# A change to a kernel

A Trainium2 kernel in raw Bass. Each change is traced through the code before it is run; then its result is given, and at the end why.

## The inputs

From the reference program:

~~~python
D_MODEL = 1024
BATCH = 1
SEQ = 512
DEPTH = 1
A_WIDTH = 256
A_GROUPS = 4
A_GDIM = A_WIDTH // A_GROUPS
CHUNK = 128
B_WIDTH = 256
POOL_WINDOWS = (2, 4, 8, 16)
B_GROUPS = len(POOL_WINDOWS)
B_GDIM = B_WIDTH // B_GROUPS
C_HEADS = 4
C_HEAD_DIM = 64
C_VDIM = 2 * C_HEAD_DIM
C_QK_WIDTH = C_HEADS * 2 * C_HEAD_DIM
C_V_WIDTH = C_HEADS * C_VDIM
Q_BLOCK = 128
N_BUCKETS = 32
MAX_EXACT = 16
MAX_DISTANCE = 128
IN_COLS = 2 * A_WIDTH + B_WIDTH + 2 * C_QK_WIDTH + C_V_WIDTH
N_BRANCH = 3
D_FF = 2816
CONV_WIDTH = 3
EPS = 1e-6
MEM_LEN = 256
A_HEADS = 8
A_HEAD_DIM = 64
A_WIDTH_2 = A_HEADS * A_HEAD_DIM
MOBA_BLOCK = 256
MOBA_TOPK = 3
G_HEADS = 4
G_WIDTH = D_MODEL - A_WIDTH_2
G_HEAD_V = G_WIDTH // G_HEADS
G_KEY_WIDTH = G_WIDTH // 2
G_HEAD_K = G_KEY_WIDTH // G_HEADS
G_GATE_RANK = 16
G_GATE_NORM = 16.0
G_CHUNK = 64
MIX_WIDTH = A_WIDTH_2 + G_WIDTH
IN_SPLITS = (A_WIDTH_2, A_WIDTH_2, A_WIDTH_2, G_KEY_WIDTH, G_KEY_WIDTH, G_WIDTH, G_GATE_RANK, G_WIDTH)
X_HEADS = 4
def setup_inputs(seed=0):
    out = dict(first_inputs(seed))
    for name, value in second_inputs(seed + 1).items():
        if name != "x":
            out[name + "_2"] = value
    return out
def setup_inputs(seed=0):
    import zlib
    import numpy as np
    out = dict(_drawn_inputs(seed))
    spreads = {}
    factors = {'b_gate': 8.0,
     'sgu_ln_g': 3.821,
     'sgu_ln_b': 8.0,
     'sgu_b': 2.968,
     'diff_lam': 6.582,
     'conv_b': 8.0,
     'b_gate_2': 2.76,
     'g_norm_2': 3.052,
     'norm_xattn_2': 8.0,
     'norm_mem_2': 7.251,
     'norm_mlp_2': 5.9}
    for name, (base, spread) in spreads.items():
        noise = np.random.default_rng([zlib.crc32(name.encode()), seed]).standard_normal(out[name].shape)
        drawn = base * np.exp(spread * noise) if base else spread * noise
        out[name] = jnp.asarray(drawn.astype(out[name].dtype))
    for name, factor in factors.items():
        out[name] = (out[name] * factor).astype(out[name].dtype)
    return out
~~~

## The kernel

This version passes the check below. Parts that the changes do not touch are left out, as marked.

~~~python
import math
import numpy as np
import concourse.bass as bass
from concourse import mybir
F32 = mybir.dt.float32
F32R = mybir.dt.float32r
U32 = mybir.dt.uint32
ALU = mybir.AluOpType
ACT = mybir.ActivationFunctionType
AX_X = mybir.AxisListType.X
P = 128
D = 1024
KT = D // P
T = 512
TT = T // P
RING = 4
AHEAD = 3
FF1 = 2816
FT1 = FF1 // P
DOWN1 = (8, 7, 7)
NB = 32
HEADS = 12
LINE = 640
NEG = -1.0e30
LAM_INIT = 0.8 - 0.6 * math.exp(0.0)
P_U, P_VA, P_POOL, P_Q, P_K, P_V, P_GATE, P_PROJ, P_WOUT, P_UP, P_DOWN = 0, 2, 4, 6, 10, 14, 18, 42, 50, 58, 102
P_END1 = P_DOWN + 3 * KT
(P_QA, P_KA, P_VA2, P_PAIRS, P_GLR, P_VG, P_XV, P_WOUT2, P_XQ, P_XO, P_UP_A, P_DOWN_A, P_UP_B, P_DOWN_B,
 P_END) = (P_END1 + n for n in (0, 4, 8, 12, 28, 29, 33, 41, 49, 57, 65, 81, 97, 113, 129))
E_U, E_VA, E_POOL, E_Q, E_K, E_V, E_GATE, E_PROJ, E_WOUT, E_UP, E_DOWN = 0, 2, 4, 6, 10, 14, 18, 42, 66, 74, 118
E_END1 = E_DOWN + KT
(E_QA, E_KA, E_VA2, E_PAIRS, E_GLR, E_VG, E_XV, E_WOUT2, E_XQ, E_XO, E_UP_A, E_DOWN_A, E_UP_B, E_DOWN_B,
 E_END) = (E_END1 + n for n in (0, 4, 8, 12, 28, 29, 33, 37, 45, 53, 61, 77, 85, 101, 109))
M = 256
MT = M // P
FF2 = 4096
# ... lines 37 to 43 stand in the diff
def _vec_columns():
    at = 0
    for name, n in (("attn_norm_g", 8), ("b_gate", 24), ("ffn_norm_g", 8), ("conv0", 22), ("conv1", 22),
                    ("conv2", 22), ("conv_b", 22), ("final_norm_g", 8), ("subln", 1), ("pool_scale", 2),
                    ("norm_mix", 8), ("b_gate2", 2), ("g_norm", 1), ("norm_xattn", 8), ("norm_mem", 8),
                    ("norm_mlp", 8), ("norm_final", 8)):
        VEC[name] = at
        at += n
    return at
NVEC = _vec_columns()
class Panel:
    def __init__(self, first, step=0, i=0):
        self.first, self.step, self.i = first, step, i
        self.slot = first % RING
        self.index = first + step * i if step else first
        self.round = first // RING + 1 + (step // RING) * i if step else first // RING + 1
    def plus(self, n):
        return Panel(self.first + n, self.step, self.i)
class Steps:
    def __init__(self, eng, sem):
        self.eng, self.sem, self.n, self.per, self.i = eng, sem, 0, 0, 0
    def enter(self, i, per):
        self.i, self.per, self.start = i, per, self.n
    def leave(self, count):
        assert self.n - self.start == self.per, (self.n - self.start, self.per)
# ... lines 69 to 85 left out
def semaphores(nc):
# ... lines 87 to 89 left out
    (s.panel_done, s.lo_ready, s.hi_ready, s.evac) = named(
        "panel_done lo_ready hi_ready evac")
# ... lines 92 to 145 left out
    (s.og_evac, s.og_squared, s.gcol_done, s.gmean_ready) = named(
        "og_evac og_squared gcol_done gmean_ready")
    (s.gpow_done, s.grow_done, s.og_normed) = named(
        "gpow_done grow_done og_normed")
    (s.y_hi, s.y_ready, s.xq_hi, s.xq_ready) = named(
        "y_hi y_ready xq_hi xq_ready")
# ... lines 152 to 189 left out
def place(nc):
    b = Names()
    base = (nc.sbuf_base + 31) // 32 * 32
    def at(name, offset, shape, dt=F32):
# ... lines 194 to 199 left out
    b.x = nxt("x", [KT, T])
    b.hh = nxt("hh", [KT, T], F32R)
    b.hl = nxt("hl", [KT, T], F32R)
    b.stage = nxt("stage", [RING, D])
    b.wh = nxt("wh", [RING, D], F32R)
    b.wl = nxt("wl", [RING, D], F32R)
# ... lines 206 to 265 left out
    b.mem = at("mem", R(60), [KT, M])
    b.oa = at("oa", R(60), [4, T])
    b.zg = at("zg", R(68), [4, T])
    b.rg = at("rg", R(76), [4, T])
    b.memh = at("memh", R(84), [KT, M], F32R)
    b.meml = at("meml", R(92), [KT, M], F32R)
    b.kx = at("kx", R(100), [KT, M])
# ... lines 273 to 281 left out
    b.masks = at("masks", R(26), [len(LEVELS) + 1, P])
    b.gsq = at("gsq", 16 * KB, [4, T])
# ... lines 284 to 293 left out
    b.yh2 = at("yh2", R(68), [KT, T], F32R)
    b.yl2 = at("yl2", R(84), [KT, T], F32R)
# ... lines 296 to 304 left out
    b.oxh = at("oxh", R(28), [KT, T], F32R)
    b.oxl = at("oxl", R(52), [KT, T], F32R)
    b.ah2 = at("ah2", R(0), [FH, T], F32R)
    b.al2 = at("al2", R(32), [FH, T], F32R)
    b.ps = nc.alloc_psum_tensor("ps", [P, 8, 512], F32)
    b.ident = b.consts[:, 0, :]
    b.ones = b.consts[:, 1, :]
# ... lines 312 to 314 left out
    b.expo = sm[:, 8:24]
# ... lines 316 to 331 left out
    b.gmean = b.small2[:, 32:48]
    b.grs = b.small2[:, 48:64]
    return b
def f32(ap):
    return ap.bitcast(F32)
def col(b, name, k):
    at = VEC[name]
    return b.vec[:, bass.ds(at + k, 1)] if not isinstance(k, int) else b.vec[:, at + k:at + k + 1]
def sync_program(nc, sp, s, b, dram, scratch, out):
# ... lines 341 to 358 left out
    for k in range(KT):
        sp.wait_ge(s.final_scaled, k + 1)
        sp.dma_start(out[P * k:P * k + P, :], b.x[:, k, :]).then_inc(s.out_done, 16)
    sp.wait_ge(s.out_done, 16 * KT)
def scalar_program(nc, act, s, b, dram, scratch, line_dram):
# ... lines 364 to 370 left out
    def hi(p):
# ... lines 372 to 374 left out
        if p.first >= RING:
            act.wait_ge(s.panel_done, p.index - RING + 1)
        A(b.wh[:, p.slot, :], b.stage[:, p.slot, :], ACT.Copy).then_inc(s.hi_ready, 1)
# ... lines 378 to 383 left out
    def x_square(k, half):
        AR(b.tmp[:, half, :], b.x[:, k, :], ACT.Square).then_inc(s.x_squared, 1)
# ... lines 386 to 389 left out
    A(b.mx[:, 0:1], b.expo[:, 0:1], ACT.Copy)
    hi(Panel(0))
    act.wait_ge(s.vec_in, 16)
    for k in range(KT):
# ... lines 394 to 398 left out
    for k in range(KT):
# ... lines 400 to 431 left out
    def gate(g, half, dst, evac):
        act.wait_ge(s.evac, evac + 1)
        bias = b.half_bg[:, g:g + 1] if isinstance(g, int) else b.half_bg[:, bass.ds(g, 1)]
        AR(dst, b.tmp[:, half, :], ACT.Tanh, bias=bias, scale=0.5).then_inc(s.gated, 1)
# ... lines 436 to 536 left out
def vector_program(nc, dve, s, b):
    V = nc.vector
# ... lines 539 to 541 left out
    def lo(p):
        if isinstance(p.index, int) and p.index >= P_END:
            return
        dve.wait_ge(s.hi_ready, p.index + 1)
        V.tensor_tensor(b.wl[:, p.slot, :], b.stage[:, p.slot, :], f32(b.wh[:, p.slot, :]),
                        ALU.subtract).then_inc(s.lo_ready, 1)
    def evac_row(p, e, dst, slot):
        dve.wait_ge(s.panel_done, p.index + 1)
        V.tensor_tensor(dst, b.ps[:, slot, :], b.rrow[:], ALU.mult).then_inc(s.evac, 1)
    def x_rest(k, name, count):
        dve.wait_ge(s.x_hi, count)
        scale = b.gg[:, bass.ds(k, 1)] if name == "gg" else col(b, name, k)
        V.scalar_tensor_tensor(b.hl[:, k, :], b.x[:, k, :], scale, f32(b.hh[:, k, :]),
                               ALU.mult, ALU.subtract).then_inc(s.h_ready, 1)
    def x_sum(half, count, sums):
        dve.wait_ge(s.x_squared, count)
        dve.wait_ge(s.sums, sums)
        V.tensor_tensor(b.sumsq[:], b.sumsq[:], b.tmp[:, half, :], ALU.add).then_inc(s.sums, 1)
    def mean(n, width=D, eps=1e-6):
        dve.wait_ge(s.col_done, n)
        V.tensor_scalar(b.mean, b.ps[:, 7, 0:4], 1.0 / width, eps, ALU.mult, ALU.add).then_inc(s.mean_ready, 1)
    st.mark(V.memset(b.expo, -0.5))
# ... lines 564 to 566 left out
    lo(Panel(0))
    dve.wait_ge(s.vec_in, 16)
    for k in range(KT):
# ... lines 570 to 572 left out
        if k in (1, 3, 5):
            lo(Panel((k + 1) // 2))
    for k in range(KT):
# ... lines 576 to 584 left out
    V.tensor_reduce(b.lam_d, prod, AX_X, ALU.add).then_inc(s.lam_dots, 1)
# ... lines 586 to 590 left out
    lo(Panel(P_U + RING))
    evac_row(Panel(P_U + 1), E_U + 1, b.u[:, 1, :], 1)
    lo(Panel(P_U + 1 + RING))
    lo(Panel(P_VA + RING))
    dve.wait_ge(s.panel_done, P_VA + 2)
    for t in range(TT):
        ins = V.tensor_scalar(b.va[:, t, :], b.ps[:, 2 + t // 2, 256 * (t % 2):256 * (t % 2) + 256],
                              b.rs[:, t:t + 1], None, ALU.mult)
        if t % 2:
            ins.then_inc(s.evac, 1)
    lo(Panel(P_VA + 1 + RING))
    evac_row(Panel(P_POOL), E_POOL, b.xb[:, 0, 16:], 0)
    lo(Panel(P_POOL + RING))
# ... lines 604 to 608 left out
    V.tensor_scalar(b.ln_var, var[:, :, 1], 1e-5, None, ALU.add).then_inc(s.ln_mean, 1)
    evac_row(Panel(P_POOL + 1), E_POOL + 1, b.xb[:, 1, 16:], 1)
    lo(Panel(P_POOL + 1 + RING))
    dve.wait_ge(s.ln_pow, 1)
    for t in range(TT):
        st.mark(V.tensor_scalar(b.va[:, t, :], b.va[:, t, :], b.ln_mv[:, 2 * t:2 * t + 1], b.ln_rs[:, t:t + 1],
                                ALU.subtract, ALU.mult))
# ... lines 616 to 618 left out
    V.tensor_tensor(b.va[:], b.va[:], b.early[:, 512:768].unsqueeze(1).to_broadcast([P, TT, 256]),
                    ALU.add).then_inc(s.v_normed, 1)
    def wsum(dst, src, shift, parts):
        st.link(V.tensor_tensor(dst[parts, 16:], src[parts, 16:], src[parts, 16 - shift:16 + T - shift], ALU.add))
# ... lines 623 to 630 left out
    V.tensor_tensor(b.pool[:, 0, :], b.pool[:, 0, :], x0[:, 16:], ALU.subtract).then_inc(s.pooled, 1)
# ... lines 632 to 638 left out
    V.tensor_tensor(b.pool[:, 1, :], b.pool[:, 1, :], x1[:, 16:], ALU.subtract).then_inc(s.pooled, 1)
    dve.wait_ge(s.lam_exps, 1)
    st.link(V.tensor_tensor(b.nlam, b.lam_e[:, 1:2], b.lam_e[:, 0:1], ALU.subtract))
    st.link(V.tensor_scalar(b.nlam, b.nlam, -LAM_INIT, None, ALU.add))
    with dve.Fori(0, 2) as i:
        for u in range(RING):
            e = E_Q + u
            evac_row(Panel(P_Q + u, RING, i), e, b.qk[:, 4 * i + u, :], e % 4)
            lo(Panel(P_Q + u + RING, RING, i))
    for f in range(2):
# ... lines 649 to 651 left out
        st.link(V.tensor_tensor(y.rearrange("p (c t) -> p c t", c=TT),
                                b.ps[:, 4 + f, :].rearrange("p (c t) -> p c t", c=TT),
                                b.early[:, P * f:P * f + P].unsqueeze(1).to_broadcast([P, TT, P]), ALU.add))
# ... lines 655 to 659 left out
    for u in range(3):
        dve.wait_ge(s.panel_done, P_V + u + 1)
        lo(Panel(P_V + u + RING))
    for t in range(TT):
        if t < TT - 1:
            dve.wait_ge(s.v_done, t + 1)
        else:
            dve.wait_ge(s.panel_done, P_V + 4)
        V.tensor_scalar(b.v[:, t, :], bank(E_V + t), b.rs[:, t:t + 1], None, ALU.mult).then_inc(s.evac, 1)
    lo(Panel(P_V + 3 + RING))
    def gate(p, g, half, slot):
# ... lines 671 to 673 left out
        evac_row(p, 0, b.tmp[:, half, :], slot)
    def score_pair(i, qb, before, biases):
        w = P * (qb + 1)
        for c in range(2):
# ... lines 678 to 680 left out
            V.tensor_tensor_reduce(b.s[:, c, pairs_offset(qb):pairs_offset(qb + 1)],
                                   b.ps[:, 4 + 2 * (qb % 2) + c, 0:w], biases[c][:, (TT - 1 - qb) * P:T], 1.0, -3.0e38,
                                   ALU.add, ALU.max, b.mx[:, n:n + 1]).then_inc(s.scored, 1)
# ... lines 684 to 686 left out
    with dve.Fori(0, 4) as i:
        st.enter(i, HEAD_STEPS)
        dve.wait_ge(s.qk_hi, 2 * i + 2)
        V.scalar_tensor_tensor(b.ql[:], b.qk[:, i, :], 0.125, f32(b.qh[:]), ALU.mult, ALU.subtract)
        V.tensor_tensor(b.kl[:], b.qk[:, 4 + i, :], f32(b.kh[:]), ALU.subtract).then_inc(s.qk_ready, 1)
        dve.wait_ge(s.v_hi, i + 1)
        V.tensor_tensor(b.vl[:], b.v[:, :, bass.ds(P * i, P)], f32(b.vh[:]), ALU.subtract).then_inc(s.v_ready, 1)
        for u in range(4):
# ... lines 695 to 700 left out
            if u not in (1, 2):
                lo(Panel(P_GATE + u + RING, RING, i))
# ... lines 703 to 705 left out
            if u == 1:
# ... lines 707 to 713 left out
                for qb in range(TT):
                    c0 = b.s[:, 0, pairs_offset(qb):pairs_offset(qb + 1)]
                    c1 = b.s[:, 1, pairs_offset(qb):pairs_offset(qb + 1)]
                    V.scalar_tensor_tensor(c0, c1, b.rec[:, 4 + qb:5 + qb], c0, ALU.mult,
                                           ALU.add).then_inc(s.blended, 1)
                lo(Panel(P_GATE + u + RING, RING, i))
            if u == 2:
                for kb in range(TT):
                    if kb == 2:
                        lo(Panel(P_GATE + u + RING, RING, i))
# ... lines 724 to 726 left out
                    V.tensor_tensor(b.tl[:, at:at + w], b.ps[:, 5 + kb % 2, 0:w], f32(b.th[:, at:at + w]),
                                    ALU.subtract).then_inc(s.turned_ready, 1)
# ... lines 729 to 732 left out
    for u in range(8):
        gate(Panel(P_GATE + 16 + u), 16 + u, u % 2, (E_GATE + 16 + u) % 4)
        lo(Panel(P_GATE + 16 + u + RING))
        if u == 1:
            dve.wait_ge(s.ocol_done, 4)
            V.tensor_scalar(b.omean, b.ps[:, 7, 0:16], 1.0 / P, 1e-5, ALU.mult, ALU.add).then_inc(s.omean_ready, 1)
            for k in range(4):
                dve.wait_ge(s.yab_hi, k + 1)
                V.tensor_tensor(b.yabl[:, k, :], b.yab[:, k, :], f32(b.yabh[:, k, :]),
                                ALU.subtract).then_inc(s.yab_ready, 1)
# ... lines 743 to 746 left out
        if 3 <= u < 7:
# ... lines 748 to 750 left out
            V.scalar_tensor_tensor(b.ycl[:, h, :], b.o[:, h, :], b.subln, f32(b.ych[:, h, :]),
                                   ALU.mult, ALU.subtract).then_inc(s.yc_ready, 1)
    with dve.Fori(0, 2) as i:
        st.enter(i, 4)
        for u in range(4):
# ... lines 756 to 758 left out
            dve.wait_ge(s.panel_done, p.index + 1)
            def branch(r, gates, dst):
                V.scalar_tensor_tensor(dst, gates, 1.0, b.ps[:, 4 * (u % 2) + r, :], ALU.add,
# ... lines 762 to 766 left out
            st.link(V.tensor_tensor(b.tmp[:, 0, :], b.tmp[:, 0, :], b.tmp[:, 1, :], ALU.add))
            dve.wait_ge(s.evac, E_PROJ + 12 * i + 3 * u + 3)
            V.tensor_tensor(b.tmp[:, 0, :], b.tmp[:, 0, :], b.sumsq[:], ALU.add).then_inc(s.m_summed, 1)
            lo(Panel(P_PROJ + u + RING, RING, i))
            dve.wait_ge(s.m_hi, j + 1)
            dve.wait_ge(s.m_summed, j + 1)
            V.scalar_tensor_tensor(b.ml[:, j, :], b.tmp[:, 0, :], 0.5, f32(b.mh[:, j, :]), ALU.mult,
                                   ALU.subtract).then_inc(s.m_ready, 1)
            dve.wait_ge(s.m_ready, j + 1)
    st.leave(2)
    def residual_loop(p0, e0, name, norm):
        V.memset(b.sumsq[:], 0.0).then_inc(s.sums, 1)
        with dve.Fori(0, 2) as i:
            for u in range(4):
                k = 4 * i + u
                p = Panel(p0 + u, RING, i)
                dve.wait_ge(s.panel_done, p.index + 1)
                V.tensor_tensor(b.x[:, k, :], b.x[:, k, :], b.ps[:, (e0 + u) % 4, :], ALU.add).then_inc(s.evac, 1)
                lo(p.plus(RING))
# ... lines 786 to 793 left out
    with dve.Fori(0, FT1 // 2) as i:
        st.enter(i, 2)
        for a in range(2):
# ... lines 797 to 801 left out
            lo(gate_p.plus(RING))
            dve.wait_ge(s.tapped, j + 1)
            dve.wait_ge(s.evac, E_UP + 4 * i + 2 * a + 1)
            st.link(V.scalar_tensor_tensor(b.cb[:, a, :], b.gb[:, a, 1:T + 1], col(b, "conv1", j), b.cb[:, a, :],
                                           ALU.mult, ALU.add))
            V.scalar_tensor_tensor(b.cb[:, a, :], b.gb[:, a, 0:T], col(b, "conv0", j), b.cb[:, a, :],
                                   ALU.mult, ALU.add).then_inc(s.conved, 1)
            evac_row(up_p, 0, b.tmp[:, a, :], (E_UP + 2 * a + 1) % 4)
            lo(up_p.plus(RING))
# ... lines 811 to 818 left out
    with dve.Fori(0, 2) as i:
        for c in range(4):
            k = 4 * i + c
            for m in range(3):
                p = Panel(P_DOWN + 3 * c + m, 12, i)
                dve.wait_ge(s.panel_done, p.index + 1)
                if m == 2:
                    V.tensor_tensor(b.x[:, k, :], b.x[:, k, :], b.ps[:, (E_DOWN + c) % 4, :],
                                    ALU.add).then_inc(s.evac, 1)
                lo(p.plus(RING))
# ... lines 829 to 833 left out
            V.tensor_tensor(b.sum2[:], b.sum2[:], b.sq2[:, c % 2, :], ALU.add).then_inc(s.sums2, 1)
    block2_vector(nc, dve, s, b, st, lo, evac_row, mean, x_rest, x_sum, residual_loop,
                  score_pair)
def act_rest(nc, dve, s, b, j, half):
    dve.wait_ge(s.act_hi, j + 1)
    dve.wait_ge(s.acted, j + 1)
    nc.vector.tensor_tensor(b.al[:, j, :], b.tmp[:, half, :], f32(b.ah[:, j, :]),
                            ALU.subtract).then_inc(s.act_ready, 1)
def gpsimd_program(nc, pool, s, b):
    G = nc.gpsimd
    G.memset(b.lines[0:HEADS, T:LINE], NEG).then_inc(s.lines_set, 1)
    pool.wait_ge(s.early_in, 64)
    G.affine_select(out=b.ws[:], in_=b.ws[:], compare_op=ALU.is_ge, fill=0.0, base=0,
                    pattern=[[0, 4], [1, P]], channel_multiplier=-1).then_inc(s.ws_masked, 1)
    def power(n):
        pool.wait_ge(s.mean_ready, n)
        G.tensor_tensor(b.rs, b.mean, b.expo[:, 0:4], ALU.pow).then_inc(s.pow_done, 1)
    power(1)
    pool.wait_ge(s.ln_mean, 1)
    G.tensor_tensor(b.ln_rs, b.ln_var, b.expo[:, 0:4], ALU.pow).then_inc(s.ln_pow, 1)
    pool.wait_ge(s.omean_ready, 1)
    G.tensor_tensor(b.ors, b.omean, b.expo, ALU.pow).then_inc(s.opow_done, 1)
    power(2)
    pool.wait_ge(s.mean_ready, 3)
    G.tensor_tensor(b.rsa, b.mean, b.expo[:, 0:4], ALU.pow).then_inc(s.pow_a, 1)
    pool.wait_ge(s.mean_b, 1)
    G.tensor_tensor(b.rs, b.mean, b.expo[:, 0:4], ALU.pow).then_inc(s.pow_done, 1)
    pool.wait_ge(s.mmean_ready, 1)
    G.tensor_tensor(b.mrs, b.mmean, b.expo[:, 0:MT], ALU.pow).then_inc(s.mpow_done, 1)
    pool.wait_ge(s.pv_done, 12)
    pool.wait_ge(s.v_ready, 8)
    pool.wait_ge(s.turned_ready, 48)
    G.memset(b.qe[:], 0.0).then_inc(s.a_cleared, 1)
# ... lines 867 to 874 stand in the diff
    MM = nc.tensor.matmul
    def three(out, wh, wl, xh, xl, start, stop):
        MM(out, wh, xh, start=start, stop=False, skip_group_check=True)
        MM(out, wh, xl, start=False, stop=False, skip_group_check=True)
        return MM(out, wl, xh, start=False, stop=stop, skip_group_check=True)
    def begin(p, e):
        pe.wait_ge(s.lo_ready, p.index + 1)
        if e is not None:
            pe.wait_ge(s.evac, e - 3)
    def w(p, a, n=P):
        return b.wh[:, p.slot, a:a + n], b.wl[:, p.slot, a:a + n]
    def features(p, e, slot, xh=None, xl=None, tiles=range(KT), last=KT, width=T, ready=None, between=None):
        xh, xl = (b.hh, b.hl) if xh is None else (xh, xl)
        begin(p, e)
        for n, k in enumerate(tiles):
            for step in (between or {}).get(n, ()):
                step()
            if ready:
                ready(k)
            wh, wl = w(p, P * n)
            ins = three(b.ps[:, slot, 0:width], wh, wl, xh[:, k, 0:width], xl[:, k, 0:width], k == 0, k == last - 1)
        ins.then_inc(s.panel_done, 1)
    def column_sums(n, sums):
        pe.wait_ge(s.sums, sums)
        if n > 1:
            pe.wait_ge(s.row_ready, n - 1)
        for t in range(TT):
            ins = MM(b.ps[:, 7, t:t + 1], b.sumsq[:, P * t:P * t + P], b.ones[:, 0:1], start=True, stop=True)
# ... lines 903 to 915 left out
    features(Panel(P_U), None, 0, ready=x_ready(0))
# ... lines 917 to 919 left out
    for m in range(2):
        p = Panel(P_VA + m)
        begin(p, None)
        for k in range(4 * m, 4 * m + 4):
            if k == 3:
                row(1)
            wh, wl = w(p, 256 * (k - 4 * m), 256)
            for t in range(TT):
                tok = slice(P * t, P * t + P)
                ins = three(b.ps[:, 2 + t // 2, 256 * (t % 2):256 * (t % 2) + 256],
                            b.hh[:, k, tok], b.hl[:, k, tok], wh, wl, k == 0 and t % 2 == 0, k == KT - 1)
        ins.then_inc(s.panel_done, 1)
# ... lines 932 to 934 left out
    MM(b.ps[0:HEADS, 4, :], b.tables[0:NB, :], b.onehot[0:NB, :], start=True, stop=True).then_inc(s.line_done, 1)
# ... lines 936 to 941 left out
    for f in range(2):
        for c in range(TT):
            for g in range(2):
                ins = MM(b.ps[64 * g:64 * g + 64, 4 + f, P * c:P * c + P],
# ... lines 946 to 949 left out
    for g in range(2):
        part = slice(64 * g, 64 * g + 64)
        for f in range(2):
            ins = MM(b.ps[part, 6 + f, :], b.poolw[part, f, :], b.pool[part, f, :], start=True, stop=True)
            if g:
                ins.then_inc(s.poolmm_done, 1)
    def tokens(first, e0, done, wait_banks=True):
        for m in range(4):
            p = Panel(first + m)
            begin(p, None)
            for t in range(TT):
                if m == 0:
                    pe.wait_ge(s.evac, e0 + t - 3)
                for n in range(2):
                    k = 2 * m + n
                    wh, wl = w(p, 512 * n, 512)
                    tok = slice(P * t, P * t + P)
                    ins = three(b.ps[:, (e0 + t) % 4, :], b.hh[:, k, tok], b.hl[:, k, tok], wh, wl,
                                k == 0, k == KT - 1)
                if m == 3 and t < TT - 1:
                    ins.then_inc(done, 1)
            ins.then_inc(s.panel_done, 1)
    tokens(P_V, E_V, s.v_done)
    def score(i, qb):
# ... lines 974 to 977 left out
        for n, (q, k) in enumerate(((b.qh, b.kh), (b.qh, b.kl), (b.ql, b.kh))):
            for c in range(2):
                part = slice(64 * c, 64 * c + 64)
                ins = MM(b.ps[:, 4 + 2 * (qb % 2) + c, 0:width], q[part, tok], k[part, 0:width], start=n == 0,
# ... lines 982 to 994 left out
    def values(n, pair, bank):
        pe.wait_ge(s.v_ready, pair + 1)
        for kb in range(TT):
            pe.wait_ge(s.turned_ready, 4 * n + kb + 1)
            at, width = turned_offset(kb), (TT - kb) * P
            ins = three(b.ps[:, bank, kb * P:T], b.vh[:, kb, :], b.vl[:, kb, :], b.th[:, at:at + width],
# ... lines 1001 to 1016 left out
    for u in range(8):
# ... lines 1018 to 1023 left out
        if u < 2:
            for h in (2 * u, 2 * u + 1):
                pe.wait_ge(s.o_squared, h + 1)
                for t in range(TT):
                    ins = MM(b.ps[:, 7, 4 * h + t:4 * h + t + 1], b.osq[:, h % 2, P * t:P * t + P],
                             b.ones[:, 0:1], start=True, stop=True)
# ... lines 1030 to 1032 left out
    with pe.Fori(0, 2) as i:
        for u in range(4):
            p = Panel(P_PROJ + u, RING, i)
            begin(p, None)
            n = 0
            for r, (xh, xl, ks) in enumerate(((b.yabh, b.yabl, (0, 1)), (b.yabh, b.yabl, (2, 3)),
# ... lines 1039 to 1043 left out
                for k in ks:
                    wh, wl = w(p, P * n)
                    ins = three(b.ps[:, 4 * (u % 2) + r, :], wh, wl, xh[:, k, :], xl[:, k, :], k == ks[0],
                                k == ks[-1])
                    n += 1
            ins.then_inc(s.panel_done, 1)
    def four_chunks(p0, e0, xh, xl, ready, between):
        for half in range(2):
            for u in range(4):
                p = Panel(p0 + u)
                if half == 0:
                    begin(p, e0 + u)
                if (half, u) in between:
                    between[half, u]()
                for k in range(4 * half, 4 * half + 4):
                    if u == 0:
                        ready(k)
                    wh, wl = w(p, P * k)
                    ins = three(b.ps[:, (e0 + u) % 4, :], wh, wl, xh[:, k, :], xl[:, k, :], k == 0, k == KT - 1)
                if half:
                    ins.then_inc(s.panel_done, 1)
# ... lines 1065 to 1067 left out
    four_chunks(P_WOUT, E_WOUT, b.mh, b.ml, lambda k: pe.wait_ge(s.m_ready, k + 1), {})
# ... lines 1069 to 1079 left out
    with pe.Fori(0, 2) as i:
        for c in range(4):
            first = 0
            for m, n in enumerate(DOWN1):
# ... lines 1084 to 1088 left out
    block2_tensor(nc, pe, s, b, MM, three, begin, w, features, column_sums, row, spread, x_ready, tokens, score, turn,
                  values, four_chunks, second_chunks)
# ... lines 1091 to 1093 left out
def block2_scalar(nc, act, s, b, dram, scratch, A, AR, hi, row, x_parts, x_square, residual_loop, exp_pair):
# ... lines 1095 to 1170 left out
    A(b.la[:], b.la[:], ACT.Ln, bias=b.ones[:, 0:1]).then_inc(s.soft_ready, 1)
# ... lines 1172 to 1176 left out
    act.wait_ge(s.kd_shift, 1)
    A(b.diag[:], b.diag[:], ACT.Exp, scale=1.0 / 16).then_inc(s.kd_exped, 1)
    hi(Panel(P_VG + 2 + RING))
    act.wait_ge(s.rs_ready, 1)
    for t in range(TT):
        if t < TT - 1:
            act.wait_ge(s.v_done, 6 + t + 1)
        else:
            act.wait_ge(s.panel_done, P_VG + 4)
        A(b.vg[:, t, :], b.ps[:, (E_VG + t) % 4, :], ACT.Copy, scale=b.rs[:, t:t + 1]).then_inc(s.evac, 1)
    A(b.qb[:].rearrange("p r t -> p (r t)"), run, ACT.Exp, scale=1.0 / 16).then_inc(s.b_exped, 1)
    hi(Panel(P_VG + 3 + RING))
    act.wait_ge(s.kd_turned, 1)
    A(b.kdt[:], b.ps[:, 4:6, :].rearrange("p r (t k) -> p r t k", t=TT), ACT.Copy).then_inc(s.kd_copied, 1)
    def memory_values(m):
        hi(Panel(P_XV + m + RING))
        if m % 4 == 3:
            act.wait_ge(s.mpow_done, 1)
            for t in range(MT):
                A(b.vx[:, t, 512 * (m // 4):512 * (m // 4) + 512], b.ps[:, (E_XV + 2 * (m // 4) + t) % 4, :],
                  ACT.Copy, scale=b.mrs[:, t:t + 1]).then_inc(s.evac, 1)
    for n, size in enumerate(LEVELS):
        act.wait_ge(s.shifted, n + 1)
        _, first, second = level_views(b.ee[:, n % 2, :], size)
        A(second, second, ACT.Exp, scale=1.0 / 16).then_inc(s.level_exped, 1)
# ... lines 1202 to 1213 stand in the diff
    for h in range(4):
        act.wait_ge(s.og_normed, h + 1)
        A(b.yh2[:, 4 + h, :], b.og[:, h, :], ACT.Copy, scale=b.half_gn).then_inc(s.y_hi, 1)
    residual_loop(P_WOUT2, E_WOUT2, "norm_xattn", 3)
    def key_parts(h):
        if h:
            act.wait_ge(s.xscore_done, 4 * h)
        A(b.kxh[:], b.kx[:, 2 * h:2 * h + 2, :], ACT.Copy).then_inc(s.xk_hi, 1)
    def value_parts(h):
        if h:
            act.wait_ge(s.xpv_done, 2 * h)
        else:
            act.wait_ge(s.evac, E_XV + 4)
        A(b.vxh[:], b.vx[:, :, 256 * h:256 * h + 256], ACT.Copy).then_inc(s.xv_hi, 1)
    def xq(j):
        act.wait_ge(s.evac, E_XQ + j + 1)
        if j >= 2:
            act.wait_ge(s.xscore_done, 4 * (j // 2))
        A(b.qxh[:, j % 2, :], b.tmp[:, j % 2, :], ACT.Copy, scale=XSCALE).then_inc(s.xq_hi, 1)
    def exps(h):
        act.wait_ge(s.xneg, h + 1)
        if h:
            act.wait_ge(s.xturned, 2 * h)
        for qb in range(TT):
            A(b.xs[:, qb, :], b.ps[:, 4 + qb // 2, M * (qb % 2):M * (qb % 2) + M], ACT.Exp,
# ... lines 1239 to 1249 left out
    act.wait_ge(s.panel_done, P_XQ + 1)
# ... lines 1251 to 1306 left out
def block2_vector(nc, dve, s, b, st, lo, evac_row, mean, x_rest, x_sum, residual_loop, score_pair):
    V = nc.vector
    def bank(e):
        return b.ps[:, e % 4, :]
    def evac_tokens(first, e0, base, dst, beside=()):
        for u in range(3):
            dve.wait_ge(s.panel_done, first + u + 1)
            lo(Panel(first + u + RING))
            if beside:
                beside[u]()
        for t in range(TT):
            if t < TT - 1:
                dve.wait_ge(s.v_done, base + t + 1)
            else:
                dve.wait_ge(s.panel_done, first + 4)
# ... lines 1322 to 1325 left out
    lo(Panel(P_QA + RING))
# ... lines 1327 to 1330 left out
    V.tensor_scalar(b.mean, b.mean, 1e-6, None, ALU.add).then_inc(s.mean_b, 1)
# ... lines 1332 to 1334 left out
    lo(Panel(P_QA + 1 + RING))
    dve.wait_ge(s.row_ready, 3)
    for u in range(8):
        evac_row(Panel(P_QA + u), 0, b.qk[:, u, :], (E_QA + u) % 4)
        if u >= 2:
            lo(Panel(P_QA + u + RING))
        if u == 3:
            dve.wait_ge(s.mem_sq, 1)
            V.tensor_reduce(b.msum[:], b.kx[:].rearrange("p k m -> p m k"), AX_X, ALU.add).then_inc(s.mem_sums, 1)
            g = b.vec[:, VEC["norm_mem"]:VEC["norm_mem"] + KT]
            V.tensor_tensor(b.mem[:], b.mem[:], g.unsqueeze(2).to_broadcast([P, KT, M]),
                            ALU.mult).then_inc(s.mem_scaled, 1)
        if u == 5:
            dve.wait_ge(s.mcol_done, 1)
            V.tensor_scalar(b.mmean, b.ps[:, 5, 0:MT], 1.0 / D, 1e-6, ALU.mult, ALU.add).then_inc(s.mmean_ready, 1)
            dve.wait_ge(s.mem_hi, 1)
            dve.wait_ge(s.mem_scaled, 1)
            V.tensor_tensor(b.meml[:], b.mem[:], f32(b.memh[:]), ALU.subtract).then_inc(s.mem_ready, 1)
# ... lines 1353 to 1355 left out
    def pair_parts(i):
        dve.wait_ge(s.qk_hi, 2 * i + 10)
        V.scalar_tensor_tensor(b.ql[:], b.qk[:, i, :], 0.125, f32(b.qh[:]), ALU.mult, ALU.subtract)
        V.tensor_tensor(b.kl[:], b.qk[:, 4 + i, :], f32(b.kh[:]), ALU.subtract).then_inc(s.qk_ready, 1)
    def pair_body(i, last):
# ... lines 1361 to 1366 left out
        def turned_rest(c, blocks):
            for kb in blocks:
# ... lines 1369 to 1371 left out
                V.tensor_tensor(b.tl[:, at:at + w], b.ps[:, 5 + kb % 2, 0:w], f32(b.th[:, at:at + w]),
                                ALU.subtract).then_inc(s.turned_ready, 1)
        def out(c):
            dve.wait_ge(s.pv_done, 2 * i + 4 + c + 1)
            part = slice(64 * c, 64 * c + 64)
            V.tensor_copy(b.oa[part, i, :], b.ps[part, 7 if c else 4, :]).then_inc(s.o_evac, 1)
        def evac(u):
# ... lines 1379 to 1384 left out
            else:
                dve.wait_ge(s.panel_done, p.index + 1)
# ... lines 1387 to 1391 left out
        lo(Panel(P_PAIRS - 1 + RING, RING, i))
# ... lines 1393 to 1398 left out
        V.tensor_tensor(b.vl[:], v, f32(b.vh[:]), ALU.subtract).then_inc(s.v_ready, 1)
        turned_rest(0, (0, 1))
        lo(Panel(P_PAIRS + RING, RING, i))
# ... lines 1402 to 1406 left out
        lo(Panel(P_PAIRS + 1 + RING, RING, i))
# ... lines 1408 to 1411 left out
        lo(Panel(P_PAIRS + 2 + RING, RING, i))
        dve.wait_ge(s.gated, i + 25)
        dve.wait_ge(s.evac, 4 * i + E_PAIRS + 2)
        V.scalar_tensor_tensor(b.rg[:, i, :], b.tmp[:, 0, :], 1.0, b.rg[:, i, :], ALU.add,
# ... lines 1416 to 1418 left out
        if last:
            lo(Panel(P_PAIRS + 3 + RING, RING, i))
# ... lines 1421 to 1433 left out
    lo(Panel(P_GLR + RING))
    for r in range(2):
        dve.wait_ge(s.logit_abs, r + 1)
        st.mark(V.tensor_scalar(b.b[:, r, :], b.ps[:, 6 + r, :], col(b, "b_gate2", r), 0.0, ALU.add, ALU.min))
# ... lines 1438 to 1441 left out
    def running_sums():
        dve.wait_ge(s.soft_ready, 1)
        st.wait()
        st.link(V.tensor_tensor(b.b[:], b.b[:], b.la[:], ALU.subtract))
        for r in range(2):
            V.tensor_tensor_scan(b.b[:, r, :], b.reset[:], b.b[:, r, :], 0.0, ALU.mult,
                                 ALU.add).then_inc(s.b_ready, 1)
    def key_decay():
# ... lines 1450 to 1452 left out
        V.tensor_tensor(kd.rearrange("p (c t) -> p c t", t=CHUNK),
                        chunks[:, :, CHUNK - 1:CHUNK].to_broadcast([P, 2 * NC, CHUNK]), chunks,
                        ALU.subtract).then_inc(s.kd_shift, 1)
# ... lines 1456 to 1466 left out
    normed_x(range(KT))
    for u, step in enumerate((running_sums, key_decay, decayed_keys)):
        dve.wait_ge(s.panel_done, P_VG + u + 1)
        lo(Panel(P_VG + u + RING))
# ... lines 1471 to 1481 left out
    def shift(n):
        if n >= 2:
            dve.wait_ge(s.level_ready, n - 1)
        v, _, _ = level_views(run, LEVELS[n])
        d, _, _ = level_views(b.ee[:, n % 2, :], LEVELS[n])
        ref = v[:, :, LEVELS[n] - 1:LEVELS[n]].to_broadcast([P, T // LEVELS[n], 2 * LEVELS[n]])
        V.tensor_tensor(d, v, ref, ALU.subtract).then_inc(s.shifted, 1)
    def apply(n):
# ... lines 1490 to 1493 left out
        _, e1, e2 = level_views(b.ee[:, n % 2, :], LEVELS[n])
        _, _, q2 = level_views(q, LEVELS[n])
        _, k1, _ = level_views(k, LEVELS[n])
        _, ke1, _ = level_views(b.ke[:, level % 2, :], LEVELS[n])
        for a in range(2):
            part = slice(64 * a, 64 * a + 64)
            dst = b.qe[part, level % 2, :, a, :]
            if LEVELS[n] < 64:
                dst = dst.rearrange("p c (n w) -> p c n w", w=LEVELS[n])
# ... lines 1503 to 1508 left out
    def take(level):
        size = LEVELS[level - 1]
        mask = b.masks[:, level, :].bitcast(U32).rearrange("p (n w) -> p n w", w=2 * size)[:, :, size:]
        for r in range(2):
            dve.wait_ge(s.level_done, 4 + 2 * (level - 1) + r + 1)
            dve.wait_ge(s.level_taken, 2 * level + r + 1 if level > 1 else 4)
            dst = b.a[:, r, :, :, :].rearrange("p t a (n w) -> p (t a) n w", w=2 * size)
            src = b.ps[:, (4 if level % 2 else 6) + r, :].rearrange("p (c n w) -> p c n w", c=2 * TT, w=size)
            V.copy_predicated(dst[:, :, :, size:], mask.unsqueeze(1).to_broadcast([P, 2 * TT, 64 // size, size]),
                              src).then_inc(s.level_taken, 1)
    shift(0)
    shift(1)
    dve.wait_ge(s.ke_cleared, 1)
    apply(0)
    dve.wait_ge(s.last_exped, 1)
    for c in range(NC - 1):
        for r in range(2):
            dve.wait_ge(s.updates_done, r + 1)
            upd = b.ps[:, 4 + r, P * c:P * c + P]
            if c == 0:
                ins = V.tensor_copy(b.states[:, r, 1, :], upd)
            else:
                dve.wait_ge(s.states_ready, 2 * c - 1 + r)
                ins = V.scalar_tensor_tensor(b.states[:, r, c + 1, :], b.states[:, r, c, :],
                                             b.ebl[:, NC * r + c:NC * r + c + 1], upd, ALU.mult, ALU.add)
            ins.then_inc(s.states_ready, 1)
    for n in range(len(LEVELS)):
        if n:
# ... lines 1537 to 1556 stand in the diff
        V.tensor_tensor(b.og[:, h, :], b.og[:, h, :], b.ps[:, 4 + h, :], ALU.mult).then_inc(s.og_normed, 1)
    for h in range(4):
        dve.wait_ge(s.y_hi, 4 + h + 1)
        V.scalar_tensor_tensor(b.yl2[:, 4 + h, :], b.og[:, h, :], b.half_gn, f32(b.yh2[:, 4 + h, :]),
                               ALU.mult, ALU.subtract).then_inc(s.y_ready, 1)
    residual_loop(P_WOUT2, E_WOUT2, "norm_xattn", 3)
    def key_rest(h):
        dve.wait_ge(s.xk_hi, h + 1)
        V.tensor_tensor(b.kxl[:], b.kx[:, 2 * h:2 * h + 2, :], f32(b.kxh[:]), ALU.subtract).then_inc(s.xk_ready, 1)
    def value_rest(h):
        dve.wait_ge(s.xv_hi, h + 1)
        V.tensor_tensor(b.vxl[:], b.vx[:, :, 256 * h:256 * h + 256], f32(b.vxh[:]), ALU.subtract).then_inc(
            s.xv_ready, 1)
    def q_chunk(j):
        if j >= 2:
            dve.wait_ge(s.xq_ready, j - 1)
        evac_row(Panel(P_XQ + j), 0, b.tmp[:, j % 2, :], (E_XQ + j) % 4)
    def q_rest(j):
        dve.wait_ge(s.xq_hi, j + 1)
        dve.wait_ge(s.evac, E_XQ + j + 1)
        V.scalar_tensor_tensor(b.qxl[:, j % 2, :], b.tmp[:, j % 2, :], XSCALE, f32(b.qxh[:, j % 2, :]),
                               ALU.mult, ALU.subtract).then_inc(s.xq_ready, 1)
    def maxima(h):
        for half in range(2):
            dve.wait_ge(s.xscore_done, 4 * h + 2 * half + 2)
            if h:
                dve.wait_ge(s.xneg, h)
            st.mark(V.tensor_reduce(b.mx[:, 2 * half:2 * half + 2],
                                    b.ps[:, 4 + half, :].rearrange("p (a m) -> p a m", a=2), AX_X, ALU.max))
# ... lines 1586 to 1593 left out
    def turned_rest_x(h):
        for mt in range(MT):
            dve.wait_ge(s.xturned_hi, 2 * h + mt + 1)
            V.tensor_tensor(b.xtl[:, mt, :], b.ps[:, 6 + mt, :], f32(b.xth[:, mt, :]),
                            ALU.subtract).then_inc(s.xturned_ready, 1)
    def out_rest(h):
        for d in range(2):
            dve.wait_ge(s.ox_hi, 2 * h + d + 1)
            V.tensor_tensor(b.oxl[:, 2 * h + d, :], b.ps[:, 6 + d, :], f32(b.oxh[:, 2 * h + d, :]),
                            ALU.subtract).then_inc(s.ox_ready, 1)
    mean(4)
    dve.wait_ge(s.row_ready, 4)
    for j in range(8):
# ... lines 1607 to 1617 left out
        if j == 0:
            lo(Panel(P_XQ + j + RING))
# ... lines 1620 to 1624 left out
        if j:
            lo(Panel(P_XQ + j + RING))
# ... lines 1627 to 1633 left out
    def rest(j, half, base):
        dve.wait_ge(s.act2_hi, base + j + 1)
        dve.wait_ge(s.acted2, base + j + 1)
        V.tensor_tensor(b.al2[:, j, :], b.tmp[:, half, :], f32(b.ah2[:, j, :]), ALU.subtract).then_inc(
            s.act2_ready, 1)
    def up_body(p0, e0, i, base):
        for u in range(4):
            j = 4 * i + u
            evac_row(Panel(p0 + u, RING, i), 0, b.tmp[:, u % 2, :], (e0 + u) % 4)
            lo(Panel(p0 + u + RING, RING, i))
# ... lines 1644 to 1647 left out
    def down_loop(p0, e0, last):
        def body(i):
            for c in range(4):
                k = 4 * i + c
                for m in range(2):
                    p = Panel(p0 + 2 * c + m, 8, i)
                    dve.wait_ge(s.panel_done, p.index + 1)
                    if m == 1:
                        V.tensor_tensor(b.x[:, k, :], b.x[:, k, :], b.ps[:, (e0 + c) % 4, :],
                                        ALU.add).then_inc(s.evac, 1)
                    lo(p.plus(RING))
# ... lines 1659 to 1678 left out
    for k in range(KT):
        V.scalar_tensor_tensor(b.x[:, k, :], b.x[:, k, :], col(b, "norm_final", k), b.ps[:, 7, :], ALU.mult,
                               ALU.mult).then_inc(s.final_scaled, 1)
def block2_tensor(nc, pe, s, b, MM, three, begin, w, features, column_sums, row, spread, x_ready, tokens, score, turn,
                  values, four_chunks, second_chunks):
# ... lines 1684 to 1690 left out
    for u in range(8):
        features(Panel(P_QA + u), E_QA + u, (E_QA + u) % 4, ready=x_ready(16) if u == 0 else None,
                 between={3: {1: [norm_rows]}, 7: {4: [memory_row]}}.get(u))
        if u == 0:
            pe.wait_ge(s.sums2, 9)
            pe.wait_ge(s.row_ready, 2)
            for t in range(TT):
                MM(b.ps[:, 7, 4 + t:5 + t], b.sum2[:, P * t:P * t + P], b.ones[:, 0:1], start=True, stop=True)
            column_sums(3, 27)
        if u == 4:
            pe.wait_ge(s.mem_sums, 1)
            for t in range(MT):
                ins = MM(b.ps[:, 5, t:t + 1], b.msum[:, P * t:P * t + P], b.ones[:, 0:1], start=True, stop=True)
# ... lines 1704 to 1742 left out
    for r in range(2):
        MM(b.ps[:, 6 + r, :], b.wgu[0:16, P * r:P * r + P], b.glr[0:16, :], start=True,
# ... lines 1745 to 1748 left out
    for h in range(4):
        part = slice(64 * (h % 2), 64 * (h % 2) + 64)
        MM(b.ps[:, 4 + h, :], b.ones[part, :], b.tmp[part, h // 2, :], start=True, stop=True).then_inc(s.level_done, 1)
    def xv(m):
        p = Panel(P_XV + m)
        begin(p, None)
        half = m // 4
        for t in range(MT):
            e = E_XV + 2 * half + t
            if m % 4 == 0:
                pe.wait_ge(s.evac, e - 3)
            for n in range(2):
                k = 2 * (m % 4) + n
                wh, wl = w(p, 512 * n, 512)
                tok = slice(P * t, P * t + P)
                ins = three(b.ps[:, e % 4, :], b.memh[:, k, tok], b.meml[:, k, tok], wh, wl, k == 0, k == KT - 1)
        ins.then_inc(s.panel_done, 1)
# ... lines 1766 to 1774 left out
    for r in range(2):
        for c in range(NC - 1):
            for a in range(2):
                head = 2 * r + a
                ins = MM(b.ps[64 * a:64 * a + 64, 4 + r, P * c:P * c + P], b.kdt[:, r, c, 64 * a:64 * a + 64],
                         b.vg[:, c, P * head:P * head + P], start=True, stop=True, skip_group_check=True)
        ins.then_inc(s.updates_done, 1)
    for level in range(1, len(LEVELS) + 1):
        pe.wait_ge(s.level_ready, level)
        for r in range(2):
            if level == 1:
                pe.wait_ge(s.states_ready, 2 * (NC - 1))
            elif level >= 3:
                pe.wait_ge(s.level_taken, 4 + 2 * (level - 3) + r + 1)
            for n in range(TT):
                c = TT * r + n
                ins = MM(b.ps[:, (4 if level % 2 else 6) + r, P * n:P * n + P], b.ke[:, level % 2, P * c:P * c + P],
                         b.qe[:, level % 2, c, :, :], start=True, stop=True)
            ins.then_inc(s.level_done, 1)
        if level < len(LEVELS):
            xv(1 + level)
    pe.wait_ge(s.qb_ready, 1)
    def from_states(h):
        r, part = h // 2, slice(64 * (h % 2), 64 * (h % 2) + 64)
        for c in range(1, NC):
            tok = slice(CHUNK * c, CHUNK * c + CHUNK)
            MM(b.ps[:, 4 + h, tok], b.states[part, r, c, :], b.qb[part, r, tok], start=c == 1,
               stop=False, skip_group_check=True)
    def within(h):
        for t in range(TT):
            tok = slice(P * t, P * t + P)
# ... lines 1806 to 1811 stand in the diff
    pe.wait_ge(s.level_taken, 4 + 2 * len(LEVELS))
    within(2)
    within(3)
    for h in (0, 1):
        from_states(h)
        within(h)
    def gated_columns():
        for n, h in enumerate(HEAD_ORDER):
            pe.wait_ge(s.og_squared, n + 1)
            if n == 0:
                pe.wait_ge(s.og_evac, 1)
            for t in range(TT):
                ins = MM(b.ps[:, 6, 4 * h + t:4 * h + t + 1], b.gsq[:, h, P * t:P * t + P], b.ones[:, 0:1],
# ... lines 1825 to 1836 stand in the diff
        pe.wait_ge(s.xq_ready, 2 * h + 2)
        if h:
            pe.wait_ge(s.xexped, 4 * h)
        for qb in range(TT):
            tok = slice(P * qb, P * qb + P)
            for d in range(2):
                ins = three(b.ps[:, 4 + qb // 2, M * (qb % 2):M * (qb % 2) + M], b.qxh[:, d, tok], b.qxl[:, d, tok],
                            b.kxh[:, d, :], b.kxl[:, d, :], d == 0, d == 1)
            ins.then_inc(s.xscore_done, 1)
    def xturn(h):
        pe.wait_ge(s.xblended, 4 * h + 4)
        if h:
            pe.wait_ge(s.ox_ready, 2 * h)
        for mt in range(MT):
            for qb in range(TT):
                ins = nc.tensor.transpose(b.ps[:, 6 + mt, P * qb:P * qb + P], b.xs[:, qb, P * mt:P * mt + P], b.ident)
            ins.then_inc(s.xturned, 1)
    def xvalues(h):
        pe.wait_ge(s.xturned_ready, 2 * h + 2)
        pe.wait_ge(s.xv_ready, h + 1)
        for d in range(2):
            for mt in range(MT):
                ins = three(b.ps[:, 6 + d, :], b.vxh[:, mt, P * d:P * d + P], b.vxl[:, mt, P * d:P * d + P],
                            b.xth[:, mt, :], b.xtl[:, mt, :], mt == 0, mt == MT - 1)
            ins.then_inc(s.xpv_done, 1)
# ... lines 1862 to 1875 left out
    four_chunks(P_XO, E_XO, b.oxh, b.oxl, lambda k: pe.wait_ge(s.ox_ready, k + 1),
# ... lines 1877 to 1886 left out
    def down_loop(p0, e0, base):
        with pe.Fori(0, 2) as i:
            for c in range(4):
                for m in range(2):
                    features(Panel(p0 + 2 * c + m, 8, i), e0 + c + 4 * i if m == 0 else None, (e0 + c) % 4,
                             xh=b.ah2, xl=b.al2, tiles=range(KT * m, KT * m + KT), last=FH,
# ... lines 1893 to 1910 left out
def down_panels(w, parts):
    per = chunk_panels(w).reshape(w.shape[1] // P, P, -1, P)
    out = np.zeros((per.shape[0], len(parts), P, KT, P), w.dtype)
    at = 0
    for m, n in enumerate(parts):
# ... lines 1916 to 1920 left out
def shape_constants():
    consts = np.stack([np.eye(P, dtype=np.float32), np.ones((P, P), np.float32)], 1)
# ... lines 1923 to 1930 left out
def level_masks():
    j, i = np.arange(P)[:, None], np.arange(P)[None]
    masks = [j == i]
    for n in LEVELS:
        masks.append((j // (2 * n) == i // (2 * n)) & (j // n % 2 == 0) & (i // n % 2 == 1))
    return np.stack(masks, 1).astype(np.float32)
def layout(a):
# ... lines 1938 to 1950 left out
    half = FF2 // 2
# ... lines 1952 to 1954 left out
    for n in range(2):
        stream += [chunk_panels(w_up2[:, half * n:half * n + half]),
                   down_panels(w_down2[half * n:half * n + half], (KT, KT))]
# ... lines 1958 to 1966 left out
    return {
# ... lines 1968 to 1970 left out
        "mem": a["mem_2"][0].T.reshape(KT, P, M).transpose(1, 0, 2),
        "x": a["x"][0].T.reshape(KT, P, T).transpose(1, 0, 2),
# ... lines 1973 to 1989 left out
~~~

## The check

Each version is built for the chip and then run in the instruction-level simulator with its race detector on. The run must end, and the outputs must be finite and agree with the reference within bounds. A version can fail by a data race, a semaphore race, a deadlock, NaN or inf, wrong values, a read of memory that it has not written, or a refusal by the build. The simulator fills memory that was never written with NaN and refuses most reads of bytes that still belong to an earlier tile.

## Change 1, to the kernel above

~~~diff
--- before.py
+++ after.py
@@ -37,7 +37,7 @@
 FH = FF2 // P // 2
 CHUNK = 128
 NC = T // CHUNK
-LEVELS = (64, 32, 16, 8, 4, 2, 1)
+LEVELS = (1, 2, 4, 8, 16, 32, 64)
 HEAD_ORDER = (2, 3, 0, 1)
 XSCALE = 1.0 / 16
 VEC = {}
@@ -867,8 +867,9 @@
     G.memset(b.a[:], 0.0).then_inc(s.a_cleared, 1)
     pool.wait_ge(s.panel_done, P_VG + 4)
     G.memset(b.ke[:], 0.0).then_inc(s.ke_cleared, 1)
-    pool.wait_ge(s.gmean_ready, 1)
-    G.tensor_tensor(b.grs, b.gmean, b.expo, ALU.pow).then_inc(s.gpow_done, 1)
+    for n, at in enumerate((8, 0)):
+        pool.wait_ge(s.gmean_ready, n + 1)
+        G.tensor_tensor(b.grs[:, at:at + 8], b.gmean[:, at:at + 8], b.expo[:, 0:8], ALU.pow).then_inc(s.gpow_done, 1)
     for n in (4, 5, 6):
         power(n)
 def tensor_program(nc, pe, s, b):
@@ -1202,12 +1203,12 @@
         A(first, first, ACT.Exp, scale=-1.0 / 16).then_inc(s.level_exped, 1)
         if n:
             memory_values(n - 1)
-    for m in (6, 7):
-        memory_values(m)
+    memory_values(6)
     act.wait_ge(s.level_ready, len(LEVELS))
     act.wait_ge(s.o_evac, 12)
     for k in range(4):
         A(b.yh2[:, k, :], b.oa[:, k, :], ACT.Copy).then_inc(s.y_hi, 1)
+    memory_values(7)
     for n, h in enumerate(HEAD_ORDER):
         act.wait_ge(s.og_done, n + 1)
         A(b.gsq[:, h, :], b.ps[:, 4 + h, :], ACT.Square).then_inc(s.og_squared, 1)
@@ -1537,20 +1538,27 @@
             apply(n)
         if n + 2 < len(LEVELS):
             shift(n + 2)
+        if n == len(LEVELS) - 1:
+            lo(Panel(P_XV + n - 1 + RING))
+            dve.wait_ge(s.panel_done, P_XV + 8)
+            for k in range(4):
+                dve.wait_ge(s.y_hi, k + 1)
+                V.tensor_tensor(b.yl2[:, k, :], b.oa[:, k, :], f32(b.yh2[:, k, :]), ALU.subtract).then_inc(
+                    s.y_ready, 1)
         if n:
             take(n)
-        lo(Panel(P_XV + n - 1 + RING))
+        if n < len(LEVELS) - 1:
+            lo(Panel(P_XV + n - 1 + RING))
     take(len(LEVELS))
-    for k in range(4):
-        dve.wait_ge(s.y_hi, k + 1)
-        V.tensor_tensor(b.yl2[:, k, :], b.oa[:, k, :], f32(b.yh2[:, k, :]), ALU.subtract).then_inc(s.y_ready, 1)
     for m in (6, 7):
         lo(Panel(P_XV + m + RING))
     for n, h in enumerate(HEAD_ORDER):
         dve.wait_ge(s.og_squared, n + 1)
         V.tensor_tensor(b.og[:, h, :], b.ps[:, 4 + h, :], b.rg[:, h, :], ALU.mult).then_inc(s.og_evac, 1)
-    dve.wait_ge(s.gcol_done, 4)
-    V.tensor_scalar(b.gmean, b.ps[:, 6, 0:16], 1.0 / P, 1e-6, ALU.mult, ALU.add).then_inc(s.gmean_ready, 1)
+    for n, at in enumerate((8, 0)):
+        dve.wait_ge(s.gcol_done, 2 * n + 2)
+        V.tensor_scalar(b.gmean[:, at:at + 8], b.ps[:, 6, at:at + 8], 1.0 / P, 1e-6, ALU.mult, ALU.add).then_inc(
+            s.gmean_ready, 1)
     for h in range(4):
         dve.wait_ge(s.grow_done, h + 1)
         dve.wait_ge(s.og_evac, 4)
@@ -1806,6 +1814,18 @@
             ins = MM(b.ps[:, 4 + h, tok], b.vg[:, t, P * h:P * h + P], b.a[:, h // 2, t, h % 2, :], start=False,
                      stop=t == TT - 1, skip_group_check=True)
         ins.then_inc(s.og_done, 1)
+    def out_part(u, half):
+        p = Panel(P_WOUT2 + u)
+        if half == 0:
+            begin(p, E_WOUT2 + u)
+        for k in range(4 * half, 4 * half + 4):
+            pe.wait_ge(s.y_ready, k + 1)
+            wh, wl = w(p, P * k)
+            ins = three(b.ps[:, (E_WOUT2 + u) % 4, :], wh, wl, b.yh2[:, k, :], b.yl2[:, k, :], k == 0, k == KT - 1)
+        if half:
+            ins.then_inc(s.panel_done, 1)
+    out_part(0, 0)
+    out_part(1, 0)
     pe.wait_ge(s.level_taken, 4 + 2 * len(LEVELS) - 2)
     from_states(2)
     from_states(3)
@@ -1825,12 +1845,16 @@
                          start=True, stop=True)
             ins.then_inc(s.gcol_done, 1)
     def gated_rows():
-        pe.wait_ge(s.gpow_done, 1)
+        pe.wait_ge(s.gpow_done, 2)
         pe.wait_ge(s.og_evac, 4)
         for h in range(4):
             spread(b.ps[:, 4 + h, :], b.grs[:, 4 * h:4 * h + 4]).then_inc(s.grow_done, 1)
-    four_chunks(P_WOUT2, E_WOUT2, b.yh2, b.yl2, lambda k: pe.wait_ge(s.y_ready, k + 1),
-                {(0, 1): gated_columns, (0, 3): gated_rows})
+    out_part(2, 0)
+    gated_columns()
+    out_part(3, 0)
+    gated_rows()
+    for u in range(4):
+        out_part(u, 1)
     second_chunks(P_WOUT2, E_WOUT2, b.yh2, b.yl2)
     def xscores(h):
         pe.wait_ge(s.xk_ready, h + 1)
~~~

### Trace

1. The diff in order.
 - `LEVELS` is reversed to (1, …, 64); it drives the masks, `shift`, `apply` and `take`.
 - Pool: `grs` is made in two halves (columns 8:16, then 0:8), with two waits on `gmean_ready` and two increments of `gpow_done`.
 - ACT: `memory_values(7)` moves behind the four `yh2` copies.
 - DVE: at n = 6, `lo`, a wait `panel_done >= P_XV + 8` and the four `yl2` subtractions come before `take(6)`. The `gmean` read of bank 6 is split, waiting on `gcol_done` 2 and then 4.
 - PE: `four_chunks` for `P_WOUT2` becomes `out_part`, with parts (0,0) and (1,0) ahead of `from_states`. `gated_rows` waits for `gpow_done` 2.

2. Reversed levels. For size 1, `shift` takes `v[:, :, 0:1]` as reference over pairs, and for size 64 column 63 over 128; the printed shapes depend on size only. `level_masks` walks the same tuple, so `masks[:, level, :]` keeps matching `LEVELS[level - 1]`. Do old rows of `ke` spoil the result? `ke` keeps values from two levels before in its second-half rows. Those rows reach PSUM, but `copy_predicated` takes only mask rows with `j // n % 2 == 0`, which are this level's fresh first halves. The columns that no level has written are finite because `ke` was cleared. `qe` is compact, 64 columns, and every level covers them all. `take(7)` has mask shape [P, 1, 64], which broadcasts as size 64 did before. Lines 1490 to 1493 and 1503 to 1508 are left out.

3. Order between takes. `take(1)` waits for `level_taken` 4. `take(2)` waits for 5 and 6, the two increments of `take(1)`. `take(7)` waits for 15 and 16, those of `take(6)`. The counts do not depend on sizes.

4. Can the new wait at n = 6 hang? DVE waits for `panel_done` P_XV+8, given by `xv(7)`, which PE runs after level 6. Level 6 needs `level_ready` 6 and `level_taken` 4+2*3+r+1 = 11 and 12, from `take(4)` at n = 4. `xv(7)` needs `lo(P_XV+7)`, issued at n = 4 (4-1+4 = 7). The DVE also waits for `y_hi`: ACT first runs `memory_values(6)`, needing `panel_done` P_XV+7 from `xv(6)`, then needs `level_ready` 7 from `apply(6)`, which stands ahead in iteration 6. There is no cycle.

5. Do `yh2` and `yl2` overwrite live data? `yl2` is 16 KB at R(84), and its first four chunks cover 84 to 92, exactly `memh`. The last readers of `memh` are the `xv` matmuls; `dve.wait_ge(s.panel_done, P_XV + 8)` puts the last of them first. `yh2` chunks 0 to 3 cover 68 to 76, the place of `zg`; the waits `level_ready` 7 and `o_evac` 12 remain. The wait that left is `panel_done` P_XV+8, which protects `memh`/`meml` at 84 to 100 and not this range. Other readers of `zg` are in lines left out.

6. `out_part(0, 0)` and `(1, 0)`. E_END1 = 126, so E_WOUT2 = 163 and E_XV = 159. The banks are 163 % 4 = 3 and 0. `begin` waits for evac 160 and 161; indices 159 and 160 are emptied by `memory_values(3)`. Banks 1 and 2 (indices 161, 162) belong to `memory_values(7)`, and parts 2 and 3 wait for evac 162 and 163. The panels P_WOUT2+0 and +1 are P_XV+8 and +9, produced by `lo` at n = 5 and n = 6, the latter before `take(6)`. P_WOUT2+2 and +3 come from the m = 6, 7 loop after `take(7)`, and PE asks for them only after `within`. The semaphores reach their values.

7. Accumulation. Parts in banks 3 and 0 start at k == 0 and continue later with no other group starting there. Between the halves PE writes banks 4 to 7 and the other WOUT2 banks. The groups stay whole.

8. Level banks. Level 6 uses 6 and 7. PE waits for `level_taken` 4+14-2 = 16 before `from_states(2)` and `(3)`, and for 18 before the rest. The early parts are not waited on by `take(7)`, whose `level_done` 17 and 18 come before them on PE.

9. `gated_columns`: heads in the order 2, 3, 0, 1 write `b.ps[:, 6, 4 * h + t:...]`, so columns 8-11, 12-15, 0-3 and 4-7, all in bank 6 on all partitions. Each head waits only for `og_squared` n+1, and n = 0 also for `og_evac` 1. `gcol_done` rises by 1 per head.
 The new DVE read is `b.ps[:, 6, 8:16]` after `gcol_done >= 2`. The question is whether PE has finished with bank 6 by then. At value 2, heads 2 and 3 are done; heads 0 and 1 still need eight matmuls into bank 6. Before the read DVE has waited for `og_squared` 4, and that same value is all PE needs for head 1. PE does not wait for `gmean_ready` before those writes. So nothing orders the DVE read of columns 8:16 with the PE writes of columns 0:8.

10. Are disjoint columns enough? The Trainium skill's PSUM page says two engines on the same bank and 32-partition quadrant collide even at disjoint columns, with `PSUM_COLLISION` raised and reads mostly wrong, and that PSUM must be guarded by bank rather than address. Both accesses span all four quadrants. The old wait for `gcol_done` 4 closed this; the split removes it for the first half.

11. Can the overlap really happen? PE reaches `gated_columns` after `out_part(2, 0)`, twelve 512-column matmuls. Meanwhile ACT can square all four heads and DVE can finish the four `og` products. PE then issues sixteen small matmuls in a burst; after the eighth, DVE is released and reads bank 6 while the ninth and later ones write it. If DVE is later, the accesses miss in time but remain unordered.

12. The rest of that chain. The second `gmean` half waits for `gcol_done` 4, after all writes. Pool writes `grs` 8:16 then 0:8 behind `gmean_ready` 1 and 2, entirely in SBUF. `gated_rows` overwrites bank 6 only after `gpow_done` 2, which follows both DVE reads.

13. Weighing. Levels, panels, evacuation counts and `memh` reuse close on printed lines. The fault is the first-half `gmean` read of bank 6 against PE's column sums for heads 0 and 1. No wait separates them, so the race detector should report a PSUM bank conflict between DVE and PE. The columns are disjoint, so values would otherwise come out right; the forecast is a data race.

Verdict before the run: it fails with a data race (chance of passing: 12 in 100).

### Result

The version failed with a data race.

~~~text
PsumBankConflict: PSUM bank conflict (core 0): DVE READ(ps) and the earlier PE WRITE(ps) both use PSUM bank 6, partitions 0-31, and nothing orders them: the earlier instruction is PE instruction #4619 and engine DVE is only synchronized with PE instructions through #4611.
Prior Instruction I-8168 :  PE Matmult out=[dt.float32@ps_set+3079:[[4096, 128], [1, 1]]] in=[dt.float32@consts_59_set+128:[[256, 128], [1, 1]], dt.float32@gsq_130_set+896:[[2048, 128], [1, 128]]] start_tensor_calc=True stop_tensor_calc=True tile_size=(128, 128) tile_position=(0, 0)  update:S[gcol_done]++1
Current Instruction I-4076 : DVE TensorScalarPtr wait:S[gcol_done]>=2 out=[dt.float32@small2_69_set+40:[[64, 128], [1, 8]]] in=[dt.float32@ps_set+3080:[[4096, 128], [1, 8]], 0.0078125, 0.000001] op0=AluOpType.mult reverse0=False op1=AluOpType.add reverse1=False apply_transpose=False is_tensor_scalar_addr=False is_scalar_tensor_tensor=False is_tensor_tensor_scan=False negate_second_output=False  update:S[gmean_ready]++1
~~~

## Trying a fix

Step 9 found it: DVE's `gcol_done>=2` covers PE through #4611, while #4619 writes bank 6, column 7, for head 1. DVE's read can be put before head 0's writes; making PE wait for `gmean_ready` 1 keeps both halves, whereas a DVE wait for 4 would undo the split.

~~~diff
--- before.py
+++ after.py
@@ -1841,4 +1841,6 @@
             if n == 0:
                 pe.wait_ge(s.og_evac, 1)
+            if n == 2:
+                pe.wait_ge(s.gmean_ready, 1)
             for t in range(TT):
                 ins = MM(b.ps[:, 6, 4 * h + t:4 * h + t + 1], b.gsq[:, h, P * t:P * t + P], b.ones[:, 0:1],
~~~

PE now starts head 0's sums after DVE's first read, and `gcol_done` 4 still guards the second. The new risk is a cycle, but the first read needs only `gcol_done` 2 and the `og` products, all fed by earlier PE work. `gmean_ready` 2 follows PE's wait. A hidden fault in left-out lines, likely around `zg` or `spread`, remains the main doubt; a pass is expected. Chance of passing: 88 in 100.

The patched version passed the check.

The run confirms that ordering the first read before head 0's sums passes; no chip ran the patched version. The patch cures the fault and keeps the split `grs` work. It gives up overlap: PE's sums for heads 0 and 1 now wait for all four `og` products. The products also wait for ACT's `og_squared`, and ACT squares what PE's earlier matmuls left in banks 4 to 7, so the new wait closes no cycle.

## Why change 1 failed

The rule comes from the message and from the Trainium skill's PSUM page: two engines in one bank and quadrant collide even at disjoint columns. Before the change, `dve.wait_ge(s.gcol_done, 4)` put the one read of the sums behind all of PE's writes to them. That page reports error 1004 and mostly wrong reads on overlap, so a chip would be harmed too whenever the accesses coincide (not run).

The trace in hindsight. The forecast was right, by the real cause. Steps 9 to 11 decided it and hold. Step 2 left part of `apply` to left-out lines, and step 5 left other readers of `zg` to them. The patched version keeps the reversed levels, the early `out_part` calls and the moved `yl2` work, so the check accepts those as well; that settles nothing about a chip.

To carry over. When one wait on a finished PSUM result is split so that a reader starts on the first part, check whether the producer, on another engine, still writes the same bank in the same quadrants, whatever the columns; if it does, those writes must be ordered against the read.
